# A change to a kernel

A Trainium2 kernel in Tile. Each change is traced through the code before it is run; then its result is given, and at the end why.

## The inputs

From the reference program:

~~~python
D_MODEL = 1024
BATCH = 1
SEQ = 256
DEPTH = 2
GRID_W = 64
CTX_LEN = 256
HEAD_DIM = 64
BLOCK = 128
ROPE_BASE = 10000.0
EPS = 1e-6
NEG_INF = -1e30
CONV_DIM = 512
CONV_WIDTH = 31
WIN_HEADS = 8
WIN_KV_HEADS = 2
WINDOW = 128
RET_HEADS = 4
RET_QK_DIM = 64
RET_V_DIM = 128
RET_CHUNK = 128
GLB_HEADS = 8
GLB_KV_HEADS = 2
N_BRANCH = 4
BRANCH_DIM = 512
D_FF = 2816
FFN_CONV_WIDTH = 3
IN_SIZES = (2 * CONV_DIM,
            WIN_HEADS * HEAD_DIM, WIN_KV_HEADS * HEAD_DIM, WIN_KV_HEADS * HEAD_DIM,
            RET_HEADS * RET_QK_DIM, RET_HEADS * RET_QK_DIM, RET_HEADS * RET_V_DIM, RET_HEADS * RET_V_DIM,
            GLB_HEADS * HEAD_DIM, GLB_KV_HEADS * HEAD_DIM, GLB_KV_HEADS * HEAD_DIM,
            N_BRANCH * D_MODEL)
IN_DIM = sum(IN_SIZES)
IN_OFFSETS = tuple(int(v) for v in np.cumsum(IN_SIZES)[:-1])
kernel_name = "hybrid_gated_branch_diffusion_trunk"
_first_inputs = setup_inputs
_narrow_inputs = setup_inputs
~~~

The reference program's inputs, by name, type and shape:

~~~text
x: float32 [1, 256, 1024]
c: float32 [1, 1024]
ctx: float32 [1, 256, 1024]
c_ctx: float32 [1024]
ada_w: float32 [2, 1024, 6144]
ada_b: float32 [2, 6144]
norm_g: float32 [2, 4, 1024]
w_in: float32 [2, 1024, 8192]
a_dw: float32 [2, 31, 512]
a_dw_b: float32 [2, 512]
a_ln_g: float32 [2, 512]
a_ln_b: float32 [2, 512]
b_sink: float32 [2, 8]
c_decay_logit: float32 [2, 2, 4]
c_gn_g: float32 [2, 512]
d_qn_g: float32 [2, 64]
d_kn_g: float32 [2, 64]
w_br: float32 [2, 4, 512, 1024]
w_o: float32 [2, 1024, 1024]
f_up: float32 [2, 1024, 5632]
f_dw: float32 [2, 3, 5632]
f_dw_b: float32 [2, 5632]
f_down: float32 [2, 2816, 1024]
~~~

## The kernel

This version passes the check below. Parts that the changes do not touch are left out, as marked.

~~~python
from collections import deque
from contextlib import ExitStack
import concourse.bass as bass
import concourse.tile as tile
from concourse import mybir
from concourse._compat import with_exitstack
F32 = mybir.dt.float32
F32R = mybir.dt.float32r
AF = mybir.ActivationFunctionType
ALU = mybir.AluOpType
AX = mybir.AxisListType.X
D = 1024
KD = 8
T = 512
EPS = 1e-6
NPAIR = 22
FD_GROUPS = ((0, 8), (8, 8), (16, 6))
V_NORM, V_ADAB, V_ADW, V_ADB, V_ALG, V_ALB, V_FDW, V_FDB, V_END = 0, 32, 80, 204, 208, 212, 216, 348, 392
R_SINK, R_DEC, R_QN, R_KN, R_END = 0, 8, 16, 80, 144
MERGE_ORDER = (1, 3, 0, 2)
NT = 42
NRAW = 4
SIDE = 8
NW = 4
class Model:
    LAT = 0.25
    OWN = {"PE": 0.0, "DVE": 0.1, "ACT": 0.1, "POOL": 0.1, "DMA": 0.25}
    def __init__(self):
        self.clock = dict.fromkeys(("PE", "DVE", "ACT", "POOL", "DMA"), 0.0)
        self.wrote, self.read, self.before, self.by = {}, {}, {}, {}
    @staticmethod
    def span(ap):
        lo = ap.offset
        return lo, lo + sum((n - 1) * st for st, n in list(ap.ap)[1:])
    def at(self, table, ap):
        e = table.get(ap.name)
        if not e:
            return 0.0
        lo, hi = self.span(ap)
        return max((t for (a, b), t in e.items() if a <= hi and lo <= b), default=0.0)
    def ready(self, ap):
        return self.at(self.wrote, ap) + self.LAT
    def last(self, name):
        return max([0.0, *self.wrote.get(name, {}).values(), *self.read.get(name, {}).values()])
# ... lines 45 to 61 left out
def _size(ap):
    n = 1
    for x in ap.shape[1:]:
        n *= x
    return n
class Engine:
    def __init__(self, model, engine, name):
        self.m, self.e, self.n = model, engine, name
    def us(self, op, out, ins, kw):
# ... lines 71 to 80 left out
        psum = any(x.space == bass.MemoryType.PSUM for x in [out, *ins])
        if self.n == "ACT":
            aps = sum(1 for k in ("scale", "bias") if k in kw and hasattr(kw[k], "shape"))
            return n * 0.833e-3 + (0.05 if psum else 0.093) + 0.093 * aps + (0.06 if "accum_out" in kw else 0)
        if self.n == "POOL":
# ... lines 86 to 88 left out
        aps = 0.06 if any(hasattr(kw.get(k), "shape") for k in ("scalar", "scalar1", "scalar2")) else 0
        if op in ("tensor_scalar", "tensor_copy", "memset") and not psum:
            return 0.06 + 0.52e-3 * n + aps
        return 0.065 + 1.04e-3 * n + aps
    def __getattr__(self, op):
        f = getattr(self.e, op)
        def call(*a, **kw):
            r = f(*a, **kw)
            isap = lambda x: hasattr(x, "dtype") and hasattr(x, "offset")
            k2, a2 = dict(kw), list(a)
            outs = [k2.pop(k) for k in ("out", "accum_out") if k in k2]
            if "out" not in kw:
                outs.insert(0, a2.pop(0))
            ins = [x for x in a2 + list(k2.values()) if isap(x)]
# ... lines 103 to 108 left out
class Flow:
    STREAMS = (("chain", 3.0), ("chain2", 3.0), ("pv", 2.0), ("main", 1.5), ("aux", 1.5), ("fill", 1.0))
    def __init__(self, model):
        self.m = model
        self.post = []
        self.q = {s: deque() for s, _ in self.STREAMS}
        self.wait = {}
        self.weights = None
        self.idle_work = deque()
    def now(self):
        return self.m.clock["PE"]
    def add(self, stream, *gens):
        self.q[stream].extend(gens)
    def after(self, gen):
        self.step(gen)
        if gen in self.wait:
            self.post.append(gen)
    def step(self, gen):
        try:
            self.wait[gen] = next(gen) or ()
            return True
        except StopIteration:
            self.wait.pop(gen, None)
            return False
    def there(self, gen, slack=0.1):
        t = self.now() + slack
        return all((x() if callable(x) else self.m.ready(x) <= t) for x in self.wait.get(gen, ()))
    def behind(self, us):
        t = self.now() + us
        return max(self.m.clock["DVE"], self.m.clock["ACT"]) > t
    def poll(self):
        did = False
        for g in list(self.post):
            if self.there(g):
                did = True
                if not self.step(g):
                    self.post.remove(g)
        if not self.behind(3.0) and self.weights():
            did = True
        for s, lim in self.STREAMS:
            q = self.q[s]
            for _ in range(2):
                if q and self.there(q[0]) and not self.behind(lim):
                    did = True
                    if not self.step(q[0]):
                        q.popleft()
        return did
    def until(self, cond):
        n = 0
        while not cond():
            n += 1
            if n > 20000:
                raise RuntimeError("nothing brings it about")
            if self.poll():
                continue
            if self.idle_work and self.there(self.idle_work[0]):
                if not self.step(self.idle_work[0]):
                    self.idle_work.popleft()
                continue
            self.m.clock["PE"] += 0.1
    def drain(self, *streams):
        self.until(lambda: not any(self.q[s] for s in streams))
    def flush(self):
        self.until(lambda: not self.post)
@with_exitstack
def trunk_kernel(
    ctx: ExitStack,
    tc: tile.TileContext,
    x_t: bass.AP,
    c_t: bass.AP,
    vec: bass.AP,
    rows: bass.AP,
    gn: bass.AP,
    cst: bass.AP,
    dist: bass.AP,
    ada_w: bass.AP,
    w_fm: bass.AP,
    w_tm: bass.AP,
# ... lines 187 to 192 left out
):
    nc = tc.nc
    PSUM = bass.MemoryType.PSUM
    model = Model()
    act, dve, pool, pe, dma = (
        Engine(model, e, n)
        for e, n in ((nc.scalar, "ACT"), (nc.vector, "DVE"), (nc.gpsimd, "POOL"), (nc.tensor, "PE"), (nc.sync, "DMA"))
    )
    flow = Flow(model)
    ctx.enter_context(tc.manual_schedule())
    const = ctx.enter_context(tc.tile_pool(name="const", bufs=1))
    wp = ctx.enter_context(tc.tile_pool(name="wp", bufs=2))
    tp = ctx.enter_context(tc.tile_pool(name="tp", bufs=1))
    sp = ctx.enter_context(tc.tile_pool(name="sp", bufs=4))
    psp = ctx.enter_context(tc.tile_pool(name="psp", bufs=1, space=PSUM))
    order = {}
    def turn(t, tag, bufs):
        h = order.setdefault(tag, [])
        if len(h) >= bufs:
            model.before[t.name] = h[-bufs]
        h.append(t.name)
        return t
    def tmp(name, dt=F32):
        return tp.tile([128, 512], dt, tag="t", name=name, bufs=NT)
    def tmps(count, name, width, dt=F32):
        if width == 512:
            return [tmp(name, dt) for _ in range(count)]
        r = []
        for _ in range(count // 2):
            t = tmp(name, dt)
            r += [t[:, 0:256], t[:, 256:512]]
        return r
    def half_tmp(name):
        return turn(tp.tile([128, 256], F32, tag="q", name=name, bufs=4), "q", 4)
    def small(n, name, bufs=4):
        return sp.tile([128, n], F32, tag=f"{name}{n}", name=name, bufs=bufs)
    CAP = {"m": 4, "s": 4, "t": 2, "v": 1}
    used = dict.fromkeys(CAP, 0)
    bank_of, freed = {}, deque()
    def avail(tag, n=1):
        return lambda: used[tag] + n <= CAP[tag] and sum(used.values()) + n <= (8 if tag == "m" else SIDE)
    def bank(tag, name):
        if not avail(tag)():
            flow.until(avail(tag))
        used[tag] += 1
        t = psp.tile([128, 512], F32, tag="p", name=name, bufs=8)
        if len(bank_of) + len(freed) >= 8:
            model.before[t.name] = freed.popleft()
        bank_of[t.name] = tag
        return t
    def free(t):
        used[bank_of.pop(t.name)] -= 1
        freed.append(t.name)
    cT = const.tile([128, KD, 2], F32, name="cT")
    cst_sb = const.tile([128, 640], F32, name="cst_sb")
    vec_sb = const.tile([128, 2, V_END], F32, name="vec_sb")
    row_sb = const.tile([128, 2, R_END], F32, name="row_sb")
# ... lines 250 to 253 left out
    xs = []
    def load_x():
        xs[:] = [[], []]
        for s in range(2):
            for k in range(0, KD, 2):
                t = tmp("xs")
                dma.dma_start(out=t, in_=x_t[:, s, k:k + 2].rearrange("p k t -> p (k t)"))
                xs[s] += [t[:, 0:256], t[:, 256:512]]
    load_x()
    ident = cst_sb[:, 0:128]
    CC = cst_sb[:, 384:512].rearrange("p (t d) -> p t d", t=2)
    SS = cst_sb[:, 512:640].rearrange("p (t d) -> p t d", t=2)
    identr = const.tile([128, 128], F32R, name="identr")
    masks = const.tile([128, 2, 128], F32R, name="masks")
    ones = const.tile([128, 1], F32, name="ones")
    mhalf = const.tile([128, 16], F32, name="mhalf")
    cS = const.tile([128, KD, 32], F32, name="cS")
    cth = const.tile([128, KD, 2], F32, name="cth")
    hh = const.tile([128, KD, T], F32R, name="hh")
    hl = const.tile([128, KD, T], F32R, name="hl")
    ada = const.tile([128, 48, 2], F32, name="ada")
    gain = const.tile([128, 4, KD, 2], F32, name="gain")
    ada_next = const.tile([128, 16, 2], F32, name="ada_next")
    gain_next = const.tile([128, KD, 2], F32, name="gain_next")
    lgs, hdws, hlgs, nsinks, tabs = [], [], [], [], []
    def layer_tables(l):
        row = lambda off, n: row_sb[:, l, off:off + n]
        lg = const.tile([128, 8], F32, name=f"lg{l}")
        lt = const.tile([128, 8], F32, name=f"lt{l}")
        dec = row(R_DEC, 8)
        dve.tensor_scalar(out=lt, in0=dec, scalar1=-1.0, scalar2=None, op0=ALU.mult)
        dve.tensor_tensor(out=lt, in0=lt, in1=dec, op=ALU.min)
        act.activation(out=lt, in_=lt, func=AF.Exp)
        dve.tensor_scalar(out=lt, in0=lt, scalar1=1.0, scalar2=None, op0=ALU.add)
        lgs.append((lg, lt, dec))
        ns = const.tile([128, 8], F32, name=f"nsink{l}")
        dve.tensor_scalar(out=ns, in0=row(R_SINK, 8), scalar1=-1.0, scalar2=None, op0=ALU.mult)
        nsinks.append(ns)
        tb = {}
        for nm, off in (("q", R_QN), ("k", R_KN)):
            ct = const.tile([128, 2, 64], F32, name=f"cc{nm}{l}")
            stb = const.tile([128, 2, 64], F32, name=f"ss{nm}{l}")
# ... lines 296 to 302 left out
            tb[nm] = (ct, stb)
        tabs.append(tb)
        hdw = const.tile([128, 124], F32, name=f"hdw{l}")
        dve.tensor_scalar(out=hdw, in0=vec_sb[:, l, V_ADW:V_ADW + 124], scalar1=0.5, scalar2=None, op0=ALU.mult)
        hdws.append(hdw)
        hlg = const.tile([128, 8], F32, name=f"hlg{l}")
        dve.tensor_scalar(out=hlg, in0=vec_sb[:, l, V_ALG:V_ALG + 8], scalar1=0.5, scalar2=None, op0=ALU.mult)
        hlgs.append(hlg)
    def finish_decays():
        for lg, lt, dec in lgs:
            act.activation(out=lt, in_=lt, func=AF.Ln)
        for lg, lt, dec in lgs:
            dve.scalar_tensor_tensor(out=lg, in0=dec, scalar=0.0, in1=lt, op0=ALU.min, op1=ALU.subtract)
# ... lines 316 to 320 left out
    dve.memset(cS, 0.0)
    act.activation(out=cth, in_=cT, func=AF.Tanh, scale=0.5)
    dve.scalar_tensor_tensor(out=cth, in0=cth, scalar=1.0, in1=cT, op0=ALU.add, op1=ALU.mult)
    dve.tensor_scalar(out=cS[:, :, 0:2], in0=cth, scalar1=0.5, scalar2=None, op0=ALU.mult)
    act.copy(identr, ident)
    act.copy(masks, cst_sb[:, 128:384].rearrange("p (t d) -> p t d", t=2))
    def high(src, hi, scale=None):
        if scale is None:
            act.copy(hi, src)
        else:
            act.activation(out=hi, in_=src, func=AF.Copy, scale=scale)
    def low(src, hi, lo, scale=None):
        if scale is None:
            dve.tensor_tensor(out=lo, in0=src, in1=hi.bitcast(F32), op=ALU.subtract)
        else:
            dve.scalar_tensor_tensor(
                out=lo, in0=src, scalar=scale, in1=hi.bitcast(F32), op0=ALU.mult, op1=ALU.subtract
            )
    def mm3(ps, sh, sl, mh, ml, start, stop):
        pe.matmul(ps, sh, mh, start=start, stop=False)
        pe.matmul(ps, sh, ml, start=False, stop=False)
        pe.matmul(ps, sl, mh, start=False, stop=stop)
    def chunks(ps_w, rh, rl, cs, nk, c0=0, pre=None):
        for k in range(nk):
            if pre:
                pre(k)
            for ps, w in ps_w:
                mm3(ps[:, cs], w[0][:, k, c0:c0 + 128], w[1][:, k, c0:c0 + 128], rh(k)[:, cs], rl(k)[:, cs],
                    k == 0, k == nk - 1)
                flow.poll()
    def rsqrt(out_, in_, n):
        pool.tensor_tensor(out=out_, in0=in_, in1=mhalf[:, :n], op=ALU.pow)
    def half(s):
        return slice(256 * s, 256 * s + 256)
    H = lambda k: hh[:, k, :]
    L = lambda k: hl[:, k, :]
    def plan_layer(l):
        full = l == 0
        tmg = lambda g: [(w_tm[l, g, i], 1024) for i in range(4)]
        fm = lambda c: [(w_fm[l, c], 1024)]
        a = []
        for c in range(4):
            a += fm(8 + c) + fm(4 + c)
        c_ = [p for c in range(4) for p in fm(c)] + tmg(3) + tmg(4)
        p = (tmg(1) + tmg(0) + a if full else a + tmg(1) + tmg(0)) + tmg(2)
        for n_, i in enumerate(MERGE_ORDER):
            if n_ == 2:
                p += c_
            for q in range(4):
                p += fm(12 + 8 * i + 2 * q) + [(w_br[l, i, q], 1024)] + fm(12 + 8 * i + 2 * q + 1)
        p += [(w_o[l, c], 1024) for c in range(8)]
        for gi, (p0, nk) in enumerate(FD_GROUPS):
            for k in range(nk):
                p += [(f_up[l, 2 * (p0 + k)], 1024), (f_up[l, 2 * (p0 + k) + 1], 1024)]
                if gi and k == 1:
                    p += [(f_d8[l, gi - 1, c], 1024) for c in range(8)]
        p += [(f_d6[l, c], 768) for c in range(8)]
        return p
    plan = plan_layer(0) + plan_layer(1)
    raws, ready = {}, {}
    pos = {"dma": 0, "split": 0, "take": 0, "live": 0}
    def w_dma():
        j = pos["dma"]
        if j < len(plan):
            pos["dma"] += 1
            src, m = plan[j]
            raws[j] = turn(wp.tile([128, 1024], F32, tag="raw", name="raw", bufs=NRAW), "raw", NRAW)
            dma.dma_start(out=raws[j][:, :m], in_=src.rearrange("p k n -> p (k n)"))
    def split_gen():
        for j, (_, m) in enumerate(plan):
            yield (lambda: pos["live"] < NW and j in raws,)
            yield (raws[j],)
            pos["live"] += 1
            hi = turn(wp.tile([128, 1024], F32R, tag="wh", name="wh", bufs=NW), "wh", NW)
            lo = turn(wp.tile([128, 1024], F32R, tag="wl", name="wl", bufs=NW), "wl", NW)
# ... lines 396 to 407 left out
    splitter = split_gen()
    flow.step(splitter)
    def split_step():
        did = False
        for _ in range(2):
            if splitter in flow.wait and flow.there(splitter, 0.3):
                flow.step(splitter)
                did = True
        return did
    flow.weights = split_step
    def take(k):
        j = pos["take"]
        pos["take"] += 1
        flow.until(lambda: pos["split"] > j)
        m = plan[j][1]
        return [t[:, :m].rearrange("p (k n) -> p k n", k=k) for t in ready.pop(j)]
    def drop():
        pos["live"] -= 1
    def ada_load(l, j):
        r = []
        for k in range(KD):
            t = tmp("adw")
            dma.dma_start(out=t, in_=ada_w[l, j, k])
            r.append(t)
        return r
    def ada_load_idle(l, j):
        t = tp.tile([128, 4, 512], F32, tag="kv", name="adk", bufs=1)
        dma.dma_start(out=t, in_=ada_w[l, j, 0:4].rearrange("k p n -> p k n"))
        r = [t[:, k, :] for k in range(4)]
        for k in range(4, KD):
            z = tp.tile([128, 512], F32, tag="zp", name="adz", bufs=4)
            dma.dma_start(out=z, in_=ada_w[l, j, k])
            r.append(z)
        return r
    ada_done = set()
    def ada_gen(l, j, raw, nxt=False):
        yield (avail("t"), *raw)
        ps = bank("t", "adp")
        for k in range(KD):
            g = k % 4
            pe.matmul(ps[32 * g:32 * g + 32, :], cS[:, k, :], raw[k], start=(k < 4), stop=(k >= 4))
            if k in (2, 5):
                yield
        yield (ps,)
        sb = tmp("adsb")
        act.copy(sb, ps)
        free(ps)
        yield (avail("t"), sb)
        pt = bank("t", "adt")
        for i in range(4):
            pe.transpose(pt[:, i * 128:(i + 1) * 128], sb[:, i * 128:(i + 1) * 128], ident)
        yield (pt,)
        o = (ada_next if nxt else ada)[:, 4 * j:4 * j + 4, :]
        dve.tensor_reduce(
            out=o, in_=pt.rearrange("p (c g r) -> p c r g", c=4, g=4)[:, :, 0:2, :], axis=AX, op=ALU.add
        )
        free(pt)
        b = vec_sb[:, l, V_ADAB + 4 * j:V_ADAB + 4 * j + 4]
        dve.tensor_tensor(out=o, in0=o, in1=b.unsqueeze(2).to_broadcast([128, 4, 2]), op=ALU.add)
        kind, hf = divmod(j, 2)
        idx = {1: 0, 2: 1, 4: 2, 5: 3}.get(kind)
        if idx is not None:
            ks = slice(4 * hf, 4 * hf + 4)
            ng = vec_sb[:, l, V_NORM + 8 * idx + 4 * hf:V_NORM + 8 * idx + 4 * hf + 4]
            dve.scalar_tensor_tensor(
                out=(gain_next[:, ks, :] if nxt else gain[:, idx, ks, :]), in0=o,
                scalar=(1.0 if idx in (0, 2) else 0.0),
                in1=ng.unsqueeze(2).to_broadcast([128, 4, 2]), op0=ALU.add, op1=ALU.mult,
            )
        ada_done.add((l, j))
    def ada_stream(l, js, nxt=False):
        for j in js:
            raw = ada_load(l, j)
            yield from ada_gen(l, j, raw, nxt)
    def ada_need(l, *js):
        return lambda: all((l, j) in ada_done for j in js)
    def norm_row(S):
        yield (avail("s"), S)
# ... lines 486 to 498 left out
    def add_sq(S, src, first):
        if first:
            act.activation(out=S, in_=src, func=AF.Square)
        else:
            q = half_tmp("q")
            act.activation(out=q, in_=src, func=AF.Square)
            dve.tensor_tensor(out=S, in0=S, in1=q, op=ALU.add)
    def new_S(name):
        return tp.tile([128, 256], F32, tag="S", name=name, bufs=4)
    hready = set()
    def need(k, segs):
        flow.until(lambda: all((s, k) in hready for s in segs))
    def modulate(which, s, b, ks=range(KD), nxt=False):
        sh0 = (0, 24)[which]
        A, G = (ada_next, gain_next) if nxt else (ada, gain[:, (0, 2)[which]])
        R = b[:, 0:256]
        prev = None
        def rest(k, t):
            dve.scalar_tensor_tensor(
                out=hl[:, k, half(s)], in0=t, scalar=A[:, sh0 + k, s:s + 1], in1=hh[:, k, half(s)].bitcast(F32),
                op0=ALU.add, op1=ALU.subtract,
            )
            hready.add((s, k))
        for k in ks:
            t = half_tmp("ht")
            dve.scalar_tensor_tensor(
                out=t, in0=xs[s][k], scalar=G[:, k, s:s + 1], in1=R, op0=ALU.mult, op1=ALU.mult
            )
            act.activation(out=hh[:, k, half(s)], in_=t, func=AF.Identity, bias=A[:, sh0 + k, s:s + 1])
            if prev:
                rest(*prev)
                yield
            prev = (k, t)
        yield
        rest(*prev)
    def residual(which, s, ys, b, Sx=None, out_dma=False):
        R = b[:, 0:256]
        prev = None
        def add(k, t):
            dve.tensor_tensor(out=xs[s][k], in0=xs[s][k], in1=t, op=ALU.add)
            if Sx is not None:
                add_sq(Sx, xs[s][k], k == 0)
            if out_dma:
                dma.dma_start(out=out[k], in_=xs[s][k])
        for k in range(KD):
            t = half_tmp("rt")
            dve.scalar_tensor_tensor(
                out=t, in0=ys[k][:, half(s)], scalar=gain[:, (1, 3)[which], k, s:s + 1], in1=R,
                op0=ALU.mult, op1=ALU.mult,
            )
# ... lines 549 to 553 left out
    def norm_chain(l, which, s, ys, S):
        nxt = which == 1
        yield (ada_need(l, 4, 5) if which == 0 else ada_need(l, 10, 11),)
        b = yield from norm_row(S)
        Sx = new_S("Sx")
        yield
        yield from residual(which, s, ys, b, Sx)
        free(b)
        b = yield from norm_row(Sx)
        yield (ada_need(l + 1, 0, 1, 2, 3) if nxt else ada_need(l, 6, 7, 8, 9),)
        yield from modulate(0 if nxt else 1, s, b, nxt=nxt)
        free(b)
    def hv(ap, nh):
        return ap.rearrange("p (h d) -> p h d", h=nh)
    def rope(dst, tmp2, src, cc, ss, lead):
        lead = (slice(None),) * lead
        dve.tensor_tensor(out=dst, in0=src, in1=cc, op=ALU.mult)
        for a, b in ((0, 32), (32, 0)):
            ia, ib = lead + (slice(a, a + 32),), lead + (slice(b, b + 32),)
            dve.tensor_tensor(out=tmp2[ia], in0=src[ib], in1=ss[ia], op=ALU.mult)
        dve.tensor_tensor(out=dst, in0=dst, in1=tmp2, op=ALU.add)
    def k_gen(l, br, st):
        off = {"B": 0, "D": 256}[br]
        kv = st["kv"]
        yield (lambda: st["kv_there"] == 4, kv)
        st["KT"] = [tmp("KT", F32R) for _ in range(4)]
        kds = []
        for p in range(2):
            kk = tmp("k0")
            k4 = kk[:, 0:256].rearrange("p (t h d) -> p t h d", t=2, h=2)
            src = kv[:, 2 * p:2 * p + 2, off:off + 128].rearrange("p t (h d) -> p t h d", h=2)
            if br == "D":
                act.activation(out=kk[:, 256:512].rearrange("p (t d) -> p t d", t=2),
                               in_=kv[:, 2 * p:2 * p + 2, off:off + 128], func=AF.Square)
                yield (kk,)
                v, r = small(4, "hv"), small(4, "hr")
# ... lines 590 to 616 left out
        for tt, kd in enumerate(kds):
# ... lines 618 to 631 left out
        for tt in tts:
# ... lines 633 to 683 left out
    def pv_gen(br, st, s, c, P):
# ... lines 685 to 688 left out
        PT = {}
        def prod(kc):
            kt = kc + (0 if s == 0 else 2)
            for i in range(2):
                pe.matmul(
                    pv[64 * i:64 * i + 64, 0:256], st["kv"][:, kt, off:off + 64],
                    PT[kc][:, 256 * i:256 * i + 256], start=(kc == 0), stop=(kc == nk - 1),
                )
# ... lines 697 to 723 left out
    def attn_gen(br, st, segs):
        st["yh"] = tmps(4, "yh", 256 * len(segs), F32R)
        st["yl"] = tmps(4, "yl", 256 * len(segs), F32R)
        for s in segs:
# ... lines 728 to 730 left out
            for c in range(4):
                g = c // 2
                yield (lambda: len(flow.q["pv"]) < 2,)
                P = {}
                for q in range(2):
# ... lines 736 to 740 left out
                    for i in range(2):
# ... lines 742 to 746 left out
                        pe.matmul(sc, lhs, st["KT"][2 * g + 1][:, k0:k0 + kw], start=False, stop=last)
                        if not last:
                            b0 = 128 if q == 0 else 0
                            pe.matmul(sc[:, b0:b0 + 128], identr, masks[:, q, :], start=False, stop=True)
# ... lines 751 to 769 left out
                    for i in range(2):
                        act.activation(
                            out=ps_[i], in_=scs[i], func=AF.Exp, scale=0.125, bias=nb[:, i:i + 1],
                            accum_out=sm[:, i:i + 1],
                        )
                    for b in banks:
                        free(b)
                    if br == "B":
                        act.activation(out=se, in_=se, func=AF.Exp)
                    yield (sm, *((se,) if br == "B" else ()))
                    if br == "B":
                        dve.tensor_tensor(out=sm, in0=sm, in1=se, op=ALU.add)
                    dve.reciprocal(out=rs, in_=sm)
                    for i in range(2):
                        P[q, i] = ps_[i]
                        if model.clock["ACT"] + 0.4 < model.clock["DVE"]:
                            act.activation(out=ps_[i], in_=ps_[i], func=AF.Copy, scale=rs[:, i:i + 1])
                        else:
                            dve.tensor_scalar(
                                out=ps_[i], in0=ps_[i], scalar1=rs[:, i:i + 1], scalar2=None, op0=ALU.mult
                            )
                gen = pv_gen(br, st, s, c, P)
                flow.step(gen)
                flow.add("pv", gen)
        yield (lambda: not flow.q["pv"],)
        st["QT"].clear()
        del st["KT"]
    def layer(l, segs):
# ... lines 798 to 803 left out
        def vcol(off, i=0):
            return vec_sb[:, l, off + i:off + i + 1]
        def seg3(t):
            return t[:, cols].rearrange("p (s t) -> p s t", s=n)
        def pair_tmp(lst, m, name, dt=F32):
            if lst[m] is None:
                lst[m - m % 2:m - m % 2 + 2] = tmps(2, name, Tq, dt)
            return lst[m]
        def tm_group(tts, evac, pre=None):
            ps = {}
            for k2 in range(4):
                wh, wl = take(2)
                for k in (2 * k2, 2 * k2 + 1):
                    if pre:
                        pre(k)
                    for tt in tts:
                        if k == 0:
                            ps[tt] = bank("m", "tm")
                        s = slice(128 * tt, 128 * tt + 128)
                        mm3(ps[tt], hh[:, k, s], hl[:, k, s], wh[:, k % 2, :], wl[:, k % 2, :], k == 0, k == KD - 1)
                        if k == KD - 1:
                            flow.after(evac(tt, ps[tt]))
                        flow.poll()
                drop()
        def to_sbuf(dst):
            def f(tt, ps):
                yield (ps,)
                t = tmp("tmo")
                act.copy(t, ps)
                free(ps)
                dst[tt] = t
            return f
        stB = {"QT": {}, "Q": {}, "ktab": (CC, SS), "qtab": (CC, SS), "nsink": nsinks[l], "kv_there": 0}
        stD = {"QT": {}, "Q": {}, "ktab": tabs[l]["k"], "qtab": tabs[l]["q"], "kv_there": 0}
        stA, stC = {}, {}
        def evac_kv(tt, ps):
            yield (ps,)
            if tt == 0:
                stB["kv"] = stD["kv"] = tp.tile([128, 4, 512], F32, tag="kv", name="kv", bufs=1)
            act.copy(stB["kv"][:, tt, :], ps)
            free(ps)
            stB["kv_there"] += 1
            stD["kv_there"] += 1
        zp, co = {}, {}
        def gate_a(c, pg, pa, box):
            yield (pg,)
            th = tmp("ath")
            act.activation(out=th[:, cols], in_=pg[:, cols], func=AF.Tanh, scale=0.5)
            free(pg)
            yield (lambda: box,)
            yield (th, pa)
            z = tp.tile([128, 2, 286], F32, tag="zp", name="zp", bufs=4)
# ... lines 856 to 860 left out
            free(pa)
            zp[c] = z
        def proj_a(pre=None):
            for c in range(4):
                pg, pa = bank("m", "pg"), bank("m", "pa")
                box = []
                w = take(8)
                if pre and c == 0:
                    w2 = take(8)
                    chunks([(pg, w), (pa, w2)], H, L, cols, KD, pre=pre)
# ... lines 871 to 873 left out
                else:
# ... lines 875 to 879 left out
                    drop()
                box.append(1)
        def conv_gen(c0):
            cs = (c0, c0 + 1)
            yield (lambda: all(c in zp for c in cs),)
            yield tuple(zp[c] for c in cs)
            for c in cs:
                co[c] = tmp("co")
                act.activation(
                    out=seg3(co[c]), in_=zp[c][:, :n, 0:256], func=AF.Identity, scale=hdw[:, c:c + 1],
                    bias=vcol(V_ADB, c),
                )
            yield tuple(co[c] for c in cs)
            for j in range(1, 31):
                for c in cs:
                    dve.scalar_tensor_tensor(
                        out=seg3(co[c]), in0=zp[c][:, :n, j:j + 256], scalar=hdw[:, 4 * j + c:4 * j + c + 1],
                        in1=seg3(co[c]), op0=ALU.mult, op1=ALU.add,
                    )
# ... lines 899 to 901 left out
        def conv_norm_gen():
            nt = len(qts)
            mv = sp.tile([128, 4, 2], F32, tag="amv", name="amv", bufs=1)
            for tt in qts:
# ... lines 906 to 910 left out
                bs = sp.tile([128, 6], F32, tag="abs", name="abs", bufs=2)
# ... lines 912 to 914 left out
            ve = sp.tile([128, 4], F32, tag="ave", name="ave", bufs=1)
            dve.tensor_scalar(out=ve[:, :nt], in0=mv[:, :nt, 1], scalar1=EPS, scalar2=None, op0=ALU.add)
            rr = sp.tile([128, 4, 2], F32, tag="arr", name="arr", bufs=1)
# ... lines 918 to 938 left out
            for c in range(4):
                th, v = tmp("ath"), tmp("av")
                t = co.pop(c)
                act.activation(
                    out=th[:, cols], in_=t[:, cols], func=AF.Tanh, scale=hlg[:, c:c + 1], bias=hlg[:, 4 + c:5 + c]
                )
                act.activation(
                    out=v[:, cols], in_=t[:, cols], func=AF.Identity, scale=vcol(V_ALG, c), bias=vcol(V_ALB, c)
                )
                yield (th, v)
# ... lines 949 to 955 left out
        CQ, CK, CV, CG = {}, {}, {}, {}
        cst_c = {}
        def proj_c():
# ... lines 959 to 964 left out
                def ev(dst, a, p, cw):
                    yield (p,)
                    t = tmp("CQK")
                    act.copy(t[:, cw], p[:, cw])
                    free(p)
                    dst[a] = t
                flow.after(ev(dst, a, p, cw))
            tm_group(range(4), to_sbuf(CV))
            gn_sb = tmp("gn")
            dma.dma_start(out=gn_sb, in_=gn[l])
            cst_c["d"] = [tmp("dist") for _ in range(4)]
            for i in range(4):
                dma.dma_start(out=cst_c["d"][i], in_=dist[:, i])
            def evac_cg(tt, ps):
                yield (ps,)
                th = tmp("cth")
                act.activation(out=th, in_=ps, func=AF.Tanh, scale=0.5)
                yield (th,)
                g = tmp("CG")
                dve.scalar_tensor_tensor(out=g, in0=th, scalar=1.0, in1=ps, op0=ALU.add, op1=ALU.mult)
                free(ps)
                dve.tensor_tensor(out=g, in0=g, in1=gn_sb, op=ALU.mult)
                CG[tt] = g
            tm_group(qts, evac_cg)
        def ret_gen():
# ... lines 990 to 992 left out
            for h in range(4):
# ... lines 994 to 998 left out
                dve.tensor_scalar(out=e1, in0=dt_[0], scalar1=lf, scalar2=None, op0=ALU.mult)
                dve.scalar_tensor_tensor(out=e1, in0=dt_[1], scalar=lb, in1=e1, op0=ALU.mult, op1=ALU.add)
                act.activation(out=e2, in_=dt_[2], func=AF.Exp, scale=lf)
                act.activation(out=e3, in_=dt_[3], func=AF.Exp, scale=lb)
                yield (e1, e3)
                act.activation(out=e1, in_=e1, func=AF.Exp)
                dve.tensor_tensor(out=e2, in0=e2, in1=e3, op=ALU.add)
                yield (e1,)
                for i in range(2):
                    d = e1[:, 384 * i:384 * i + 128]
                    dve.tensor_tensor(out=d, in0=d, in1=ident, op=ALU.add)
                r = slice(64 * (h % 2), 64 * (h % 2) + 64)
                q, k = CQ[h // 2], CK[h // 2]
                scD = {}
                for s in segs:
                    for kind, js in ((("ll", (0, 1)), ("cl", (2, 3))) if s == 0 else (("cc", (2, 3)),)):
                        yield (avail("s"), q, k)
                        b = bank("s", "csc")
                        for i, j in enumerate(js):
                            pe.matmul(
                                b[:, 256 * i:256 * i + 256], k[r, 128 * j:128 * j + 128], q[r, half(s)],
                                start=True, stop=True,
                            )
                        yield (b,)
                        t = tmp("scD")
                        dve.scalar_tensor_tensor(
                            out=t, in0=b, scalar=0.125, in1=(e2 if kind == "cl" else e1), op0=ALU.mult, op1=ALU.mult
                        )
                        free(b)
                        scD[kind] = t
                yield (avail("v"),)
                o = bank("v", "co")
                hs = slice(128 * h, 128 * h + 128)
                for tt in qts:
                    s, qq = divmod(tt, 2)
                    src = ([("ll", 0, 0), ("ll", 1, 1), ("cl", 0, 2), ("cl", 1, 3)] if s == 0
                           else [("cc", 0, 2), ("cc", 1, 3)])
                    yield tuple(scD[kind] for kind, _, _ in src)
                    for i, (kind, jc, kt) in enumerate(src):
                        a = 256 * jc + 128 * qq
                        pe.matmul(
# ... lines 1040 to 1044 left out
                bs = sp.tile([128, 4, 6], F32, tag="cbs", name="cbs", bufs=2)
                mv = sp.tile([128, 4, 2], F32, tag="cmv", name="cmv", bufs=2)
# ... lines 1047 to 1075 left out
        def combine(m, pg, pb, box, first, last):
            yield (pg,)
            th = tmp("mth")
            act.activation(out=th[:, cols], in_=pg[:, cols], func=AF.Tanh, scale=0.5)
            free(pg)
            yield (lambda: box,)
# ... lines 1082 to 1086 left out
            free(pb)
            if not first:
                dve.tensor_tensor(out=acc[m][:, cols], in0=acc[m][:, cols], in1=th[:, cols], op=ALU.add)
            if last:
# ... lines 1091 to 1094 left out
                low(acc[m][:, cols], ah[:, cols], al[:, cols], scale=0.5)
        def merge(st, first=False, last=False, there=None):
            wb = None
            for m in range(KD):
# ... lines 1099 to 1103 left out
                if m % 2 == 0:
                    wb = take(4)
                if there and m == 0:
                    flow.until(there)
                chunks([(pb, wb)], lambda k: st["yh"][k], lambda k: st["yl"][k], cols, 4, c0=128 * (m % 2))
                if m % 2:
                    drop()
                box.append(1)
            st.clear()
        def project(which, rh, rl, nk, ys, first, last):
            tail = 3 if last and full else 0
            end = last and l == 1 and which == 1
            Ss = {s: new_S("Sy") for s in segs} if last else {}
            got = {s: 0 for s in segs}
            def ev(m, p, cs, ss):
                yield (p,)
                pair_tmp(ys, m, "ys")
                if first:
                    act.copy(ys[m][:, cs], p[:, cs])
                else:
                    dve.tensor_tensor(out=ys[m][:, cs], in0=ys[m][:, cs], in1=p[:, cs], op=ALU.add)
                free(p)
                if last:
                    for s in ss:
                        yield (ys[m][:, half(s)],)
                        add_sq(Ss[s], ys[m][:, half(s)], m == 0)
                        got[s] += 1
            def chain(s):
                yield (lambda: got[s] == KD,)
                if end:
                    b = yield from norm_row(Ss[s])
                    yield
                    yield from residual(1, s, ys, b, out_dma=True)
                    free(b)
                else:
                    yield from norm_chain(l, which, s, ys, Ss[s])
            if last:
                hready.clear()
                for s in segs:
                    flow.add(("chain", "chain2")[s], chain(s))
            held = []
            for m in range(KD):
                p = bank("m", "op")
                w = take(nk)
                cs, ss = (cols, segs) if m < KD - tail else (half(0), segs[:1])
                chunks([(p, w)], rh, rl, cs, nk)
                flow.after(ev(m, p, cs, ss))
                if m >= KD - tail:
                    held.append((m, w))
                else:
                    drop()
            for m, w in held:
                p = bank("m", "op")
                chunks([(p, w)], rh, rl, half(1), nk)
                drop()
                flow.after(ev(m, p, half(1), segs[1:]))
        gh, gl = [None] * NPAIR, [None] * NPAIR
        def fw(j, c):
            i = V_FDW + 44 * j + c
            return vec_sb[:, l, i:i + 1]
        def conv_center(v, p, c):
            act.activation(out=v[:, cols], in_=p[:, cols], func=AF.Identity, scale=fw(1, c), bias=vcol(V_FDB, c))
        def conv_sides(v, p, c):
            for j, a, b in ((0, 1, 0), (2, 0, 1)):
                dve.scalar_tensor_tensor(
                    out=seg3(v)[:, :, a:a + 255], in0=seg3(p)[:, :, b:b + 255], scalar=fw(j, c),
                    in1=seg3(v)[:, :, a:a + 255], op0=ALU.mult, op1=ALU.add,
                )
        def ffn_act(p, pa, pb, box):
# ... lines 1173 to 1179 left out
            th = tmp("fth")
            act.activation(out=th[:, cols], in_=va[:, cols], func=AF.Tanh, scale=0.5)
            yield (th,)
            dve.scalar_tensor_tensor(
# ... lines 1184 to 1200 left out
        def up_pair(p, banks=None, ws=None, cs=cols, pre=None):
            pa, pb = banks or (bank("m", "fa"), bank("m", "fb"))
            box = []
            if pre and not ws:
                chunks([(pa, take(8)), (pb, take(8))], H, L, cs, KD, pre=pre)
                drop()
# ... lines 1207 to 1212 left out
            drop()
            box.append(1)
        def down(gi, ys):
            p0, nk = FD_GROUPS[gi]
            rh = lambda k: gh[p0 + k]
            def rl(k):
                return gl[p0 + k]
            flow.until(lambda: all(p in up_done for p in range(p0, p0 + nk - 1)))
            flow.until(lambda: p0 + nk - 1 in up_done)
            project(1, rh, rl, nk, ys, gi == 0, gi == 2)
            for k in range(nk):
                gh[p0 + k] = gl[p0 + k] = None
        qg = lambda br, st: [q_gen(l, br, st, (2 * s, 2 * s + 1)) for s in segs]
        def go(stream, *gens):
            for g in gens:
                flow.add(stream, g)
# ... lines 1229 to 1244 left out
        go("aux", *qg("D", stD))
        go("main", attn_gen("D", stD, segs))
        merge(stB, first=True)
        flow.drain("aux", "main", "pv")
        if full:
            go("fill", conv_gen(0), conv_gen(2))
        go("fill", conv_norm_gen())
        merge(stD)
        proj_c()
        go("main", ret_gen())
        merge(stA, there=lambda: not flow.q["fill"])
        flow.drain("main")
        go("aux", ada_stream(l, range(4, 10) if l == 0 else (6, 7, 8)))
        merge(stC, last=True)
        flow.drain("aux")
        if l == 0:
            load_x()
        js = (10, 11) if l == 0 else (9, 10, 11)
        for i, j in enumerate(js):
            flow.idle_work.append(ada_gen(l, j, (ada_load if i else ada_load_idle)(l, j)))
        flow.flush()
        ys = [None] * KD
        project(0, lambda k: acch[k], lambda k: accl[k], KD, ys, True, True)
        if full:
            banks = [bank("m", "f0") for _ in range(4)]
            ws = [take(8) for _ in range(4)]
            chunks(list(zip(banks, ws)), H, L, half(0), KD, pre=lambda k: need(k, (0,)))
            for p in range(2):
                up_pair(p, banks[2 * p:2 * p + 2], ws[2 * p:2 * p + 2], half(1), pre=lambda k: need(k, (1,)))
        else:
            up_pair(0, pre=lambda k: need(k, (0,)))
            up_pair(1)
        flow.until(lambda: not flow.idle_work)
        if l == 0:
            go("aux", ada_stream(1, (0, 2, 1, 3), nxt=True))
        ys = [None] * KD
        for gi, (p0, nk) in enumerate(FD_GROUPS):
            for p in range(p0, p0 + nk):
                if p > 1:
                    up_pair(p)
                if gi and p == p0 + 1:
                    down(gi - 1, ys)
        flow.drain("aux")
        if l == 0:
            for i, j in enumerate((4, 5)):
                flow.idle_work.append(ada_gen(1, j, (ada_load if i else ada_load_idle)(1, j)))
        down(2, ys)
        if l == 0:
            flow.until(lambda: not flow.idle_work)
        else:
            flow.drain("chain")
    raw0 = {j: ada_load(0, j) for j in (0, 2)}
    for _ in range(2):
        w_dma()
    raw0.update({j: ada_load(0, j) for j in (1, 3)})
    for _ in range(NRAW - 2):
        w_dma()
    S0 = [new_S("Sx") for _ in range(2)]
    for s in range(2):
        for k in range(KD):
            add_sq(S0[s], xs[s][k], k == 0)
    def start_chain(s):
        b = yield from norm_row(S0[s])
        yield (ada_need(0, 0, 2),)
        yield from modulate(0, s, b, range(0, 4))
        yield (ada_need(0, 1, 3),)
        yield from modulate(0, s, b, range(4, 8))
        free(b)
    for j in (0, 2, 1, 3):
        flow.add("main", ada_gen(0, j, raw0.pop(j)))
    flow.add("chain", start_chain(0))
    flow.add("chain2", start_chain(1))
    layer(0, [0, 1])
    layer(1, [0])
_ARGS = ["x_t", "c_t", "vec", "rows", "gn", "cst", "dist", "ada_w", "w_fm", "w_tm", "w_br", "w_o", "f_up", "f_d8",
         "f_d6"]
def _layout(inp):
# ... lines 1322 to 1324 left out
    A = {}
    def feat(v):
        return v.reshape(v.shape[:-1] + (-1, 128))
# ... lines 1328 to 1331 left out
    for l in range(2):
# ... lines 1333 to 1341 left out
        ]
        vecs.append(np.concatenate(parts, axis=0).T)
        rws.append(np.concatenate([
            g["b_sink"][l], g["c_decay_logit"][l].reshape(8), g["d_qn_g"][l], g["d_kn_g"][l],
        ]))
# ... lines 1347 to 1368 left out
    def units(w, n):
        k, c = w.shape[-2:]
        w = w.reshape(w.shape[:-2] + (k // 128, 128, c // n, n))
        return np.moveaxis(w, (-2, -3), (-4, -3))
# ... lines 1373 to 1389 left out
def kernel(**inputs):
# ... lines 1391 to 1398 left out
    for name in _ARGS:
        a = arrs[name]
        arrays[f"in_{name}"] = a
        args.append(nc.dram_tensor(f"in_{name}", a.shape, _mybir.dt.from_np(a.dtype), kind="ExternalInput").ap())
    args.append(nc.dram_tensor("out_x", (8, 128, 256), F32, kind="ExternalOutput").ap())
# ... lines 1404 to 1409 left out
~~~

## The check

Each version is built for the chip and then run in the instruction-level simulator with its race detector on. The run must end, and the outputs must be finite and agree with the reference within bounds. A version can fail by a data race, a semaphore race, a deadlock, NaN or inf, wrong values, a read of memory that it has not written, or a refusal by the build. The simulator fills memory that was never written with NaN and refuses most reads of bytes that still belong to an earlier tile. Tile gives a tile its slot at its first write; tiles of one tag take their slots in the order in which the code first writes them, while other ready work may be reordered; a deadlock over slots is found when the kernel is built.

## Change 1, to the kernel above

~~~diff
--- before.py
+++ after.py
@@ -18,7 +18,7 @@
 V_NORM, V_ADAB, V_ADW, V_ADB, V_ALG, V_ALB, V_FDW, V_FDB, V_END = 0, 32, 80, 204, 208, 212, 216, 348, 392
 R_SINK, R_DEC, R_QN, R_KN, R_END = 0, 8, 16, 80, 144
 MERGE_ORDER = (1, 3, 0, 2)
-NT = 42
+NT = 58
 NRAW = 4
 SIDE = 8
 NW = 4
@@ -161,9 +161,10 @@
                 raise RuntimeError("nothing brings it about")
             if self.poll():
                 continue
-            if self.idle_work and self.there(self.idle_work[0]):
-                if not self.step(self.idle_work[0]):
-                    self.idle_work.popleft()
+            g = next((g for g in self.idle_work if self.there(g)), None)
+            if g:
+                if not self.step(g):
+                    self.idle_work.remove(g)
                 continue
             self.m.clock["PE"] += 0.1
     def drain(self, *streams):
@@ -269,8 +270,7 @@
     mhalf = const.tile([128, 16], F32, name="mhalf")
     cS = const.tile([128, KD, 32], F32, name="cS")
     cth = const.tile([128, KD, 2], F32, name="cth")
-    hh = const.tile([128, KD, T], F32R, name="hh")
-    hl = const.tile([128, KD, T], F32R, name="hl")
+    hh, hl = [None] * KD, [None] * KD
     ada = const.tile([128, 48, 2], F32, name="ada")
     gain = const.tile([128, 4, KD, 2], F32, name="gain")
     ada_next = const.tile([128, 16, 2], F32, name="ada_next")
@@ -352,8 +352,8 @@
         pool.tensor_tensor(out=out_, in0=in_, in1=mhalf[:, :n], op=ALU.pow)
     def half(s):
         return slice(256 * s, 256 * s + 256)
-    H = lambda k: hh[:, k, :]
-    L = lambda k: hl[:, k, :]
+    H = lambda k: hh[k]
+    L = lambda k: hl[k]
     def plan_layer(l):
         full = l == 0
         tmg = lambda g: [(w_tm[l, g, i], 1024) for i in range(4)]
@@ -429,15 +429,6 @@
             t = tmp("adw")
             dma.dma_start(out=t, in_=ada_w[l, j, k])
             r.append(t)
-        return r
-    def ada_load_idle(l, j):
-        t = tp.tile([128, 4, 512], F32, tag="kv", name="adk", bufs=1)
-        dma.dma_start(out=t, in_=ada_w[l, j, 0:4].rearrange("k p n -> p k n"))
-        r = [t[:, k, :] for k in range(4)]
-        for k in range(4, KD):
-            z = tp.tile([128, 512], F32, tag="zp", name="adz", bufs=4)
-            dma.dma_start(out=z, in_=ada_w[l, j, k])
-            r.append(z)
         return r
     ada_done = set()
     def ada_gen(l, j, raw, nxt=False):
@@ -515,16 +506,18 @@
         prev = None
         def rest(k, t):
             dve.scalar_tensor_tensor(
-                out=hl[:, k, half(s)], in0=t, scalar=A[:, sh0 + k, s:s + 1], in1=hh[:, k, half(s)].bitcast(F32),
+                out=hl[k][:, half(s)], in0=t, scalar=A[:, sh0 + k, s:s + 1], in1=hh[k][:, half(s)].bitcast(F32),
                 op0=ALU.add, op1=ALU.subtract,
             )
             hready.add((s, k))
         for k in ks:
+            if hh[k] is None:
+                hh[k], hl[k] = tmp("hh", F32R), tmp("hl", F32R)
             t = half_tmp("ht")
             dve.scalar_tensor_tensor(
                 out=t, in0=xs[s][k], scalar=G[:, k, s:s + 1], in1=R, op0=ALU.mult, op1=ALU.mult
             )
-            act.activation(out=hh[:, k, half(s)], in_=t, func=AF.Identity, bias=A[:, sh0 + k, s:s + 1])
+            act.activation(out=hh[k][:, half(s)], in_=t, func=AF.Identity, bias=A[:, sh0 + k, s:s + 1])
             if prev:
                 rest(*prev)
                 yield
@@ -820,7 +813,7 @@
                         if k == 0:
                             ps[tt] = bank("m", "tm")
                         s = slice(128 * tt, 128 * tt + 128)
-                        mm3(ps[tt], hh[:, k, s], hl[:, k, s], wh[:, k % 2, :], wl[:, k % 2, :], k == 0, k == KD - 1)
+                        mm3(ps[tt], hh[k][:, s], hl[k][:, s], wh[:, k % 2, :], wl[:, k % 2, :], k == 0, k == KD - 1)
                         if k == KD - 1:
                             flow.after(evac(tt, ps[tt]))
                         flow.poll()
@@ -1014,7 +1007,7 @@
                     for kind, js in ((("ll", (0, 1)), ("cl", (2, 3))) if s == 0 else (("cc", (2, 3)),)):
                         yield (avail("s"), q, k)
                         b = bank("s", "csc")
-                        for i, j in enumerate(js):
+                        for j in js:
                             pe.matmul(
                                 b[:, 256 * i:256 * i + 256], k[r, 128 * j:128 * j + 128], q[r, half(s)],
                                 start=True, stop=True,
@@ -1139,6 +1132,7 @@
                     yield from norm_chain(l, which, s, ys, Ss[s])
             if last:
                 hready.clear()
+                hh[:], hl[:] = [None] * KD, [None] * KD
                 for s in segs:
                     flow.add(("chain", "chain2")[s], chain(s))
             held = []
@@ -1261,7 +1255,7 @@
             load_x()
         js = (10, 11) if l == 0 else (9, 10, 11)
         for i, j in enumerate(js):
-            flow.idle_work.append(ada_gen(l, j, (ada_load if i else ada_load_idle)(l, j)))
+            flow.idle_work.append(ada_gen(l, j, ada_load(l, j)))
         flow.flush()
         ys = [None] * KD
         project(0, lambda k: acch[k], lambda k: accl[k], KD, ys, True, True)
@@ -1286,8 +1280,8 @@
                     down(gi - 1, ys)
         flow.drain("aux")
         if l == 0:
-            for i, j in enumerate((4, 5)):
-                flow.idle_work.append(ada_gen(1, j, (ada_load if i else ada_load_idle)(1, j)))
+            for j in (4, 5):
+                flow.idle_work.append(ada_gen(1, j, ada_load(1, j)))
         down(2, ys)
         if l == 0:
             flow.until(lambda: not flow.idle_work)
~~~

### Trace

1. The hunks, in order.
- `NT` 42 to 58: slots of tag "t" (2 KiB per partition each).
- `until`: picks the first ready generator of `idle_work` instead of its head, and removes that one.
- `hh`, `hl`: const tiles become lists of `None`.
- `H`, `L`: index the lists.
- `ada_load_idle` goes, and with it the "kv" and "zp" tiles `adk` and `adz`.
- `modulate`: allocates `hh[k]`, `hl[k]` with `tmp` and writes their halves.
- `tm_group`: operands become `hh[k][:, s]`, `hl[k][:, s]`.
- `ret_gen`: `for i, j in enumerate(js)` becomes `for j in js`; bank "csc" is affected.
- `project`: resets both lists when `last`.
- Two idle-load sites use `ada_load` for every j.

2. Space. Each const tile was 8 × 512 × 4 = 16384 bytes per partition, so 32768 bytes leave. The 16 new slots add 16 × 2048 = 32768 bytes. The net change is zero. Tags "kv" (4 × 512 × 4 = 8192 bytes) and "zp" (four slots, 2 × 286 × 4 = 2288 bytes before padding) remain in use by `kv` and `z`; `adz` at 2048 bytes was smaller than `z`, so no slot size shifts. The total is unchanged.

3. `until`. Can two idle generators clash over PSUM? Each `ada_gen` yields on `avail("t")` and then calls `bank("t", ...)`. It frees `adp` before asking for `adt`, so none holds one "t" bank while wanting another. `CAP["t"]` is 2, and a generator that lacks a bank is simply not ready. A bare `yield` gives `()`, for which `there` is true. Each generator writes its own `o` columns: j=10 writes 40:44 and j=11 writes 44:48. Generators are truthy, so `if g:` works. Interleaving costs nothing in correctness.

4. Who writes `hh[k]` before its first read? At the start `start_chain(0)` and `start_chain(1)` run `modulate(0, s, b, range(0, 4))`, then `range(4, 8)`. For k=0 the first chain to arrive finds `None` and allocates the pair; the second finds the tiles and fills its own half. `rest` runs one k later and reads `hh[k]` through the same list entry. `hready.add((s, k))` follows the `hl` write, and consumers such as `chunks(..., pre=lambda k: need(k, (0,)))` poll before calling `rh(k)`. Middle trip k=4: the entry is still `None` after the first range, so it is allocated. Last trip k=7: the trailing `rest(*prev)` finishes it. The wiring at the start of a layer is left out (lines 1229 to 1244), so the `pre` used there cannot be read.

5. Does the reset in `project` strike a list still being used? `hready.clear()` sits next to it and already marks the old contents as obsolete. For `which=0` the last readers are the gate projections in `merge(stC, last=True)`, whose PE instructions are issued before `project(0, ...)`. For `which=1`, `gi == 2` comes after all `up_pair` calls. APs are resolved at issue, so clearing the Python entries does not alter issued instructions. The chains that refill are added after the clear. In layer 1 the second `modulate` fills only half 0, and `up_pair` reads only `cols`; the `merge` projections' exact operands are in unseen lines. Before that, layer 1 takes both halves, which `norm_chain` in layer 0 supplies for s=0 and s=1.

6. Slots of tag "t". In layer 0, after `load_x()`, there are 8 `xs` tiles, up to 16 `acch`/`accl` tiles (allocation unseen), 16 `adw` tiles, then 8 `ys` and 16 new `hh`/`hl`: 64 if all overlapped. Do they? The first `hh` comes after `got[s] == KD`, `norm_row`, `residual` and a second `norm_row`; by then only the three held outputs of segment 1 can still read `acch`. Those matmuls do not depend on `hh`, so they can run and release the acc slots. Idle `adw` tiles are released by `ada_gen`, whose matmuls read only `cS` and the loads; before `modulate` starts, `ada_need(l, 6, 7, 8, 9)` and the gain for 4, 5 are met already. In layer 1 the tiles are half as many for acc (8) and ys (4), 4 for the live `xs`, 24 for `adw`, and 16 for `hh`/`hl`: 56, below 58. No cycle appears in the printed lines, though a full proof needs the left-out ones.

7. Types. `hh[k]` is F32R, 512 columns, in the same tag that already holds F32R `KT`. `hh[k][:, half(s)].bitcast(F32)` is a 256-column view as before. The matmul operands have the same partitions and widths. This is legal.

8. `ret_gen`. The loop body still uses `i`: `b[:, 256 * i:256 * i + 256]`. What is `i` there? Earlier in the same head, `for i in range(2): d = e1[:, 384 * i:384 * i + 128]` binds it and leaves `i = 1`. Between that loop and the matmuls the printed lines bind `r`, `q`, `k`, `scD`, `s`, `kind`, `js`, `b`, `j`, but not `i`. So there is no NameError.
- h=0, s=0, kind "ll", js=(0, 1): j=0 writes `b[:, 256:512]` with `start=True`; j=1 writes `b[:, 256:512]` again with `start=True`.
- kind "cl", js=(2, 3): again both go to columns 256:512.
- s=1, "cc": the same. The later `for i, (kind, jc, kt) in enumerate(src)` binds `i` again, but h=1 passes the `range(2)` loop first and restores 1. h=3 behaves alike.

9. The reader: `dve.scalar_tensor_tensor(out=t, in0=b, scalar=0.125, in1=..., ...)` takes the whole 512 columns. Columns 0:256 of this tile have no writer. `b` is a fresh tile of tag "p" with 8 slots, all used earlier by projections, so those bytes belong to a former tile. Does anything fill them? `bank` only allocates, and both matmuls target the upper half. The Trainium skill's PSUM page says that a `first_mm` matmul clears the written-bits over the bank but leaves the data, so the lower half keeps the old tile's bytes. The simulator refuses such a read.

10. Could it surface as another class? The two writes to one half are on the PE, and matmuls complete in program order, so no race arises. Overwritten scores for j=0 would give wrong values, but the DVE read comes earlier than any output comparison.

11. Weighing. The certain fault on every schedule is the read of `b[:, 0:256]` in the first head of layer 0. A slot deadlock from the larger tag "t" demand would be met sooner, at build, but step 6 found no cycle. The forecast is a refused read of bytes that this tile never wrote.

Verdict before the run: it reads memory that it has not written, or goes out of bounds (chance of passing: 2 in 100).

### Result

The version read memory that it had not written, or went out of bounds.

~~~text
RuntimeError: Attempt to read data for psum tensor csc_4267 (id: 219) accessed memory that's potentially conflicting with
  - atp_4107 (line 239, id: 214)
~~~

## Trying a fix

Steps 8 and 9 found this fault: `csc_4267` (id 219) is the "csc" bank whose columns 0:256 stay unwritten, and `atp_4107` (line 239, id 214) is the earlier tile whose bytes still lie there. A repair must give `i` back to the loop over `js`.

~~~diff
--- before.py
+++ after.py
@@ -1008,5 +1008,5 @@
                         yield (avail("s"), q, k)
                         b = bank("s", "csc")
-                        for j in js:
+                        for i, j in enumerate(js):
                             pe.matmul(
                                 b[:, 256 * i:256 * i + 256], k[r, 128 * j:128 * j + 128], q[r, half(s)],
~~~

With `i` counting 0 and 1, the two matmuls fill columns 0:256 and 256:512 before the DVE reads all 512. The patch adds no tile and no wait. What remains is the rest of change 1: the build got past slot allocation with 58 slots of tag "t", so a deadlock is unlikely. A wrong value from the per-k `hh` and `hl` tiles, or from reads in left-out lines, could still have been hidden behind the first stop. Chance of passing: 91 in 100.

The patched version passed the check.

The pass confirms that binding `i` again cures the fault, and that the rest of change 1 passes with it; the patched version was not run on a chip. The patch takes back one header line and gives up none of the change's aims: `NT = 58`, the per-k `hh` and `hl` tiles and the new idle loop stay. No run tested any of those hunks alone, so none is proven by itself.

## Why change 1 failed

The rule that decides is the checker's: it refuses most reads of bytes that still belong to an earlier tile, this DVE read among them. Before the change, `enumerate(js)` gave `i` the values 0 and 1, so the two matmuls wrote all 512 columns before the DVE read them.

On a chip the fault would do harm too (not run). The code uses `a = 256 * jc + 128 * qq`, so `jc` 0 would take scores made from stale PSUM data, and the scores of the first `j` are lost. The Trainium skill's PSUM page says `first_mm` clears bits, not data.

The trace in hindsight. The forecast was right. Step 8 decided it by tracing the leftover `i = 1`, and step 9 by matching it to the full-width read; both hold. Recounted: 32768 bytes leave and 32768 arrive; 8 + 16 + 16 + 8 + 16 = 64; 8 + 4 + 4 + 24 + 16 = 56. These two sums leave out the `adsb` tiles, which `tmp` also takes from tag "t", so 56 is not the whole demand and "below 58" in step 6 proves nothing. Step 9's "all used earlier by projections" is a guess: the message names an `atp` tile, and the call of `bank` that asks for it is not printed. Steps 4, 5 and 6 leaned on left-out lines. The patched version keeps `NT = 58`, the `tmp` lists for `hh` and `hl` and the new idle loop, which settles the slot-deadlock doubt and the reset in `project` for the check.

To carry over. When an edit drops an index from a loop header, search the body for that name and find what value an earlier loop in the same function leaves in it; then compare the columns written with the columns the next reader takes.
